# A change to a kernel

A Trainium2 kernel in Tile. Each change is traced through the code before it is run; then its result is given, and at the end why.

## The inputs

From the reference program:

~~~python
D_MODEL = 1024
BATCH = 1
SEQ = 1024
DEPTH = 1
D_MIX = D_MODEL
D_MLSTM = D_MIX // 2
N_MLSTM_HEADS = 4
MLSTM_HEAD_DIM = D_MLSTM // N_MLSTM_HEADS
D_NA = D_MIX - D_MLSTM
N_NA_HEADS = 8
NA_HEAD_DIM = D_NA // N_NA_HEADS
GRID_W = 64
WIN_H_MAX = 8
WIN_W = 16
CHUNK = 128
CONV_W = 3
N_GATE = 4 * N_MLSTM_HEADS
D_FF = 4 * D_MODEL
D_PLE = 256
RMS_EPS = 1e-6
SPLITS = (D_MLSTM, D_MLSTM, D_MLSTM, D_MLSTM, N_GATE, D_NA, D_NA, D_NA)
D_IN_PROJ = sum(SPLITS)
kernel_name = "hybrid_mlstm_natten_block"
_first_inputs = setup_inputs
_narrow_inputs = setup_inputs
~~~

The reference program's inputs, by name, type and shape:

~~~text
x: float32 [1, 1024, 1024]
p: float32 [1, 1, 1024, 256]
norm1_g: float32 [1, 1024]
w_in: float32 [1, 1024, 3600]
conv_w: float32 [1, 3, 1024]
conv_b: float32 [1, 1024]
gate_b: float32 [1, 16]
mlstm_norm_g: float32 [1, 4, 128]
q_norm_g: float32 [1, 8, 64]
k_norm_g: float32 [1, 8, 64]
rpb: float32 [1, 8, 15, 31]
w_out: float32 [1, 1024, 1024]
norm2_g: float32 [1, 1024]
w_ff1: float32 [1, 1024, 4096]
w_ff2: float32 [1, 4096, 1024]
ple_norm_g: float32 [1, 1024]
w_ple_gate: float32 [1, 1024, 1024]
w_ple_up: float32 [1, 256, 1024]
~~~

## The kernel

This version passes the check below. Parts that the changes do not touch are left out, as marked.

~~~python
import numpy as np
import concourse.bacc as _bacc
import concourse.bass as bass
import concourse.tile as tile
from concourse import mybir
from concourse._compat import with_exitstack
from concourse.bass_utils import run_bass_kernel_spmd
F32 = mybir.dt.float32
F32R = mybir.dt.float32r
AF = mybir.ActivationFunctionType
ALU = mybir.AluOpType
PSUM = bass.MemoryType.PSUM
DRAM = bass.MemoryType.DRAM
P = 128
T = 1024
D = 1024
KT = 8
NFILL = 1
NB0 = 3
LAG = 3
FINI = 2
TBJ = (0, 2, 4, 6)
MKEEP = 0
ORD = ('m0', 'n0', 'm1', 'n1', 'm2', 'm3', 'n2', 'n3')
GMC = (0, 2, 3, 4, 5)
FF = 4096
NEG = -1.0e30
EPS = 1e-6
KC0 = (0, 8, 24, 40)
KW = (24, 32, 32, 24)
V_G1, V_G2, V_G3, V_CW, V_CB, V_QG, V_KG = 0, 8, 16, 24, 48, 56, 60
NVEC = 64
C_ID, C_TF, C_TB, C_MF, C_MB, C_BLK, C_CM = 0, 128, 256, 384, 512, 640, 768
NCON = 768 + sum(KW)
@with_exitstack
def tile_block(ctx, tc, xT, pT, w_in, w_out, w_ff1, w_ff2, w_gate, w_up, vecs, gate_b, ng, rpbp, con,
# ... lines 37 to 39 left out
    V, S, G, TE = nc.vector, nc.scalar, nc.gpsimd, nc.tensor
    def dump(name, ap):
        if name in dbg:
            nc.sync.dma_start(dbg[name], ap)
    cp = ctx.enter_context(tc.tile_pool(name="cp", bufs=1))
    big = ctx.enter_context(tc.tile_pool(name="big", bufs=1))
    wp_ctx = tc.tile_pool(name="wp", bufs=2)
    wp = wp_ctx.__enter__()
    dr = ctx.enter_context(tc.tile_pool(name="dr", bufs=1, space=DRAM))
    pmm = ctx.enter_context(tc.tile_pool(name="pmm", bufs=3, space=PSUM))
    def utile(name):
        return big.tile([P, T], F32R, tag="u", bufs=16, name=name)
    def utile32(name):
        return big.tile([P, T], F32, tag="u", bufs=16, name=name)
    def htile(name):
        return big.tile([P, T], F32, tag="h", bufs=8, name=name)
    def mmps(name):
        return pmm.tile([P, 512], F32, tag="mm", name=name)
    vec = cp.tile([P, NVEC], F32, name="vec")
    x_raw = {}
    def vcol(off, j):
        return vec[:, off + j : off + j + 1]
    cn = cp.tile([P, NCON], F32, name="cn")
    ident = cn[:, C_ID : C_ID + P]
    blk = cn[:, C_BLK : C_BLK + P]
    ones = cp.tile([P, P], F32, name="ones")
    V.memset(ones, 1.0)
    epsc = cp.tile([P, 1], F32, name="epsc")
    V.memset(epsc, EPS)
    mhalf = cp.tile([P, 64], F32, name="mhalf")
    V.memset(mhalf, -0.5)
    qgs = cp.tile([P, 4], F32, name="qgs")
    Rb = cp.tile([P, T], F32, name="Rb")
    vd = dr.tile([T, 512], F32, name="vd")
    ogd = dr.tile([T, 512], F32, name="ogd")
    nvd = dr.tile([T, 512], F32, name="nvd")
    qnd = [dr.tile([P, T], F32, name=f"qnd{t}") for t in range(8)]
    upd = [dr.tile([P, T], F32, name=f"upd{e}") for e in range(8)]
    mqd = [dr.tile([P, T], F32, name=f"mqd{t}") for t in range(8)]
    zd = [dr.tile([P, FF // 256, T], F32, name=f"zd{i}") for i in range(3)]
    zd.append(dr.tile([P, FF // 256, 512], F32, name="zd3"))
    Md = dr.tile([P, P], F32, name="Md")
    rnd = [dr.tile([16, P], F32, name=f"rnd{t}") for t in range(8)]
    tabI = [dr.tile([P, 15 * KW[cb]], F32, name=f"tabI{cb}") for cb in range(4)]
    tabU = [dr.tile([P, 15 * KW[cb]], F32, name=f"tabU{cb}") for cb in range(4)]
    last_lo, t_last = [None], [None, None]
    def split(pool, raw, n, tag, name, bufs=None, act_hi=True, lo_eng=None):
        hi = pool.tile([P, n], F32R, tag=tag + "h", name=name + "h", bufs=bufs)
        lo = pool.tile([P, n], F32R, tag=tag + "l", name=name + "l", bufs=bufs)
        if act_hi:
            S.activation(hi, raw, AF.Copy)
        else:
            V.tensor_copy(hi, raw)
        last_lo[0] = (lo_eng or V).tensor_tensor(lo, raw, hi.bitcast(F32), op=ALU.subtract).ins
        return hi, lo
    def load_w(src, kt, n, name, pool=None, tag="w", act_hi=True):
        pool = pool or wp
        raw = pool.tile([P, kt * n], F32, tag=tag + "r", name=name + "r", bufs=3)
        nc.sync.dma_start(raw.rearrange("p (k n) -> p k n", n=n), src)
        hi, lo = split(pool, raw, kt * n, tag, name, act_hi=act_hi)
        v = lambda t: t.rearrange("p (k n) -> p k n", n=n)
        return v(hi), v(lo)
    def wview(w, k0, k1, c0, c1):
        return w[k0 * P : k1 * P, c0:c1].rearrange("(k p) n -> p k n", p=P)
    def passes(ahi, alo, bhi, blo):
        return ((ahi, bhi), (ahi, blo), (alo, bhi))
    def sumsq_to_rstd(acc, cols, name):
        n = len(cols)
        ps = mmps(name + "ps")
        for i in range(n):
            TE.matmul(ps[:, i : i + 1], acc[:, i * P : (i + 1) * P], ones[:, 0:1], start=True, stop=True)
        ms = cp.tile([P, KT], F32, tag="ms", name=name + "ms", bufs=2)
        V.tensor_scalar(ms[:, :n], ps[:, :n], 1.0 / D, EPS, op0=ALU.mult, op1=ALU.add)
        rs = cp.tile([P, KT], F32, tag="rs", name=name + "rs", bufs=2)
        G.tensor_tensor(rs[:, :n], ms[:, :n], mhalf[:, :n], op=ALU.pow)
        return rs
    def bcast_rstd(rs, cols, name, ps_=None):
        for i0 in range(0, len(cols), 4):
            pr = (ps_ or mmps)(f"{name}R{i0}")
            for i in range(i0, i0 + 4):
                TE.matmul(pr[:, (i - i0) * P : (i - i0 + 1) * P], rs[:, i : i + 1].broadcast_to([P, P]), ident,
                          start=True, stop=True)
            S.activation(Rb[:, cols[i0] * P : (cols[i0] + 4) * P], pr, AF.Copy)
    def sw_blocks(j, h1, h2, g1, g2, ta, tb, alloc, B, own):
        def block(nm, src, g):
            hi, lo = alloc(nm, j)
            if g is None:
                t_last[1] = S.activation(hi, src, AF.Copy).ins
                t_last[0] = V.tensor_tensor(lo, src, hi.bitcast(F32), op=ALU.subtract).ins
            else:
                S.activation(hi, src, AF.Copy, scale=g)
                V.scalar_tensor_tensor(lo, src, g, hi.bitcast(F32), op0=ALU.mult, op1=ALU.subtract)
            B[nm, j] = hi, lo
# ... lines 133 to 137 left out
        S.activation(t3, b12, AF.Copy, scale=g1)
        V.scalar_tensor_tensor(t3, b22, g2, t3, op0=ALU.mult, op1=ALU.subtract)
        V.scalar_tensor_tensor(t2, b11, g1, t3, op0=ALU.mult, op1=ALU.add)
# ... lines 141 to 143 left out
        G.tensor_tensor(d1, b12, b11, op=ALU.subtract)
        block("t3", t3, None)
        block("t1", d1, g1)
        V.scalar_tensor_tensor(t4, b21, g2, t2, op0=ALU.mult, op1=ALU.subtract)
        block("t4", t4, None)
    def sw_prep(nm, srcs, s1, E_):
        raw = []
        for f in range(2):
            r = wp.tile([P, T], F32, tag="wr", name=f"{nm}_{f}r", bufs=3)
            nc.sync.dma_start(r.rearrange("p (k n) -> p k n", n=P), srcs[f])
            raw.append(r)
        a11, a12, a21, a22 = raw[0][:, 0:512], raw[0][:, 512:], raw[1][:, 0:512], raw[1][:, 512:]
        w = {}
        def put(t_, n, names, x_):
            hi, lo = split(wp, t_, n, "w", f"{nm}_{x_}")
            v = lambda y_: y_.rearrange("p (s k n) -> p s k n", k=4, n=P)
            for i, y_ in enumerate(names):
                w[y_] = v(hi)[:, i], v(lo)[:, i]
        put(raw[0], T, ("11", "12"), "a")
        E_.tensor_tensor(s1, a21, a22, op=ALU.add)
        E_.tensor_tensor(a21, a11, a21, op=ALU.subtract)
        E_.tensor_tensor(a11, s1, a11, op=ALU.subtract)
        E_.tensor_tensor(a12, a12, a11, op=ALU.subtract)
        put(raw[0], T, ("s2", "s4"), "b")
        put(raw[1], T, ("s3", "22"), "c")
        w["ins"] = last_lo[0]
        put(s1, 512, ("s1",), "d")
        return w
    def sw_prods(nm, w, B, z, part, ps_):
        def prod(an, bn):
            ps = ps_(f"{nm}_{an}_{bn}")
            for j in range(4):
                for i, (x_, y_) in enumerate(passes(w[an][0][:, j], w[an][1][:, j], *B[bn, j])):
                    TE.matmul(ps, x_, y_, start=j == 0 and i == 0, stop=j == 3 and i == 2)
            return ps
        add = lambda o, a, b: V.tensor_tensor(o, a, b, op=ALU.add)
# ... lines 180 to 192 left out
    def ps_mix(pool, tag):
        def ps_(name):
            nps[0] += 1
            return mmps(name) if nps[0] % 8 in (5, 6, 7) else pool.tile([P, 512], F32, tag=tag, name=name)
        return ps_
    uhi, ulo = [], []
    gates = cp.tile([P, KT, 16], F32, name="gates")
    gk = {n: cp.tile([P, 64], F32, name=n) for n in ("aa", "MP", "wpv", "wj", "enm")}
    pj_ctx = tc.tile_pool(name="pj", bufs=2)
    pj = pj_ctx.__enter__()
    ngb = pj.tile([P, 512], F32, name="ngb", bufs=1)
    gbb = pj.tile([P, 16], F32, name="gbb", bufs=1)
    m0p_ctx = tc.tile_pool(name="m0p", bufs=5, space=PSUM)
    m0p = m0p_ctx.__enter__()
    def tok_proj(c0, nm, evac, steps=None):
        ws = [load_w(wview(w_in, k, k + 4, c0, c0 + 256), 4, 256, f"{nm}_{k}") for k in (0, 4)]
        return (steps or tok_steps)(ws, nm, evac)
    def tok_steps(ws, nm, evac):
        for j in range(KT):
            js = slice(j * P, (j + 1) * P)
            ps = mmps(f"{nm}p{j}")
            for k in range(KT):
                wh, wl = ws[k // 4]
                for i, (a, b) in enumerate(passes(uhi[k][:, js], ulo[k][:, js], wh[:, k % 4], wl[:, k % 4])):
                    TE.matmul(ps[:, :256], a, b, start=k == 0 and i == 0, stop=k == KT - 1 and i == 2)
            t_ = pj.tile([P, 256], F32, tag="B", name=f"{nm}t{j}", bufs=3)
            evac(t_, ps[:, :256], j)
            yield
    def tok_halves(ws, nm, evac):
        pss = [(mmps(f"{nm}p{j}") if j > 4 else m0p.tile([P, 512], F32, tag="m0", name=f"{nm}p{j}"))[:, :256] for j in range(KT)]
        for k in range(KT):
            wh, wl = ws[k // 4]
            for j in range(KT):
                js = slice(j * P, (j + 1) * P)
                ps = pss[j]
                for i, (a, b) in enumerate(passes(uhi[k][:, js], ulo[k][:, js], wh[:, k % 4], wl[:, k % 4])):
                    TE.matmul(ps, a, b, start=k == 0 and i == 0, stop=k == KT - 1 and i == 2)
                if k == KT - 1:
                    with tc.issue_after(t_last[1]):
                        evac(pj.tile([P, 256], F32, tag="B", name=f"{nm}t{j}", bufs=3), ps, j)
            yield
    def proj_o(q, steps=None):
        cs = slice(q * 256, (q + 1) * 256)
        def evac(t_, ps, j):
            S.activation(t_, ps, AF.Sigmoid, scale=rs1[:, j : j + 1])
            V.tensor_tensor(t_, t_, ngb[:, cs], op=ALU.mult)
            nc.sync.dma_start(ogd[j * P : (j + 1) * P, cs], t_)
        return tok_proj(1536 + q * 256, f"o{q}", evac, steps)
    def proj_nv(q):
        def evac(t_, ps, j):
            S.activation(t_, ps, AF.Copy, scale=rs1[:, j : j + 1])
            nc.sync.dma_start(nvd[j * P : (j + 1) * P, q * 256 : (q + 1) * 256], t_)
        return tok_proj(3088 + q * 256, f"nv{q}", evac)
    with tc.tile_pool(name="m0", bufs=2) as m0:
        acc = wp.tile([P, T], F32, tag="wl", name="acc")
        def tm_weights(g, interleave=None):
            n = 256 + 16 * (g == 0)
            hi = m0.tile([P, KT, n], F32R, tag="tmh", name=f"tm{g}h")
            lo = m0.tile([P, KT, n], F32R, tag="tml", name=f"tm{g}l")
            def put(ks, cs, raw):
                S.activation(hi[:, ks, cs], raw, AF.Copy)
                V.tensor_tensor(lo[:, ks, cs], raw, hi[:, ks, cs].bitcast(F32), op=ALU.subtract)
            for k in range(0, KT, 2):
                raw = wp.tile([P, 2, 256], F32, tag="wr", name=f"tm{g}r{k}", bufs=3)
                nc.sync.dma_start(raw, wview(w_in, k, k + 2, 1024 + 256 * g, 1280 + 256 * g))
                if interleave:
                    interleave(k)
                    interleave(k + 1)
                put(slice(k, k + 2), slice(0, 256), raw)
                if k == 0 and g == 0:
                    raw = wp.tile([P, KT, 16], F32, tag="wr", name="tmgr", bufs=3)
                    nc.sync.dma_start(raw, wview(w_in, 0, KT, 2048, 2064))
                    put(slice(0, KT), slice(256, 272), raw)
            return hi, lo
        def load_x(k):
            xr = wp.tile([P, T], F32, tag="wh", name=f"xr{k}")
            nc.scalar.dma_start(xr, xT[k * P : (k + 1) * P, :])
            h, l = utile(f"uh{k}"), utile(f"ul{k}")
            S.activation(h, xr, AF.Copy, scale=vcol(V_G1, k))
            V.scalar_tensor_tensor(l, xr, vcol(V_G1, k), h.bitcast(F32), op0=ALU.mult, op1=ALU.subtract)
            if k == 0:
                S.activation(acc, xr, AF.Square)
            else:
                sq = wp.tile([P, T], F32, tag="wl", name=f"sq{k}")
# ... lines 277 to 281 left out
        uph = m0.tile([P, 2, T], F32R, tag="tmh", name="uph")
        upl = m0.tile([P, 2, T], F32R, tag="tml", name="upl")
        for k in range(2):
            prw, urw = (wp.tile([P, T], F32, tag="wr", name=f"{nm}raw{k}", bufs=3) for nm in "pu")
            ph = m0.tile([P, T], F32R, tag="uph", name=f"p{k}h")
            pl = m0.tile([P, T], F32R, tag="upl", name=f"p{k}l")
# ... lines 288 to 297 left out
        for e in range(8):
            up = htile(f"up{e}")
            es = slice(e * P, (e + 1) * P)
            for hf in range(2):
                hs = slice(hf * 512, (hf + 1) * 512)
                ps = m0p.tile([P, 512], F32, tag="m0", name=f"up{e}_{hf}")
                for k in range(2):
                    (wh, wl), (ph, pl) = pu["u", k], pu["p", k]
                    for i, (a, b) in enumerate(passes(wh[:, es], wl[:, es], ph[:, hs], pl[:, hs])):
                        TE.matmul(ps, a, b, start=k == 0 and i == 0, stop=k == 1 and i == 2)
                S.activation(up[:, hs], ps, AF.Copy)
            ups.append(up)
        g0w = tm_weights(0, interleave=load_x)
        for e in range(8):
            nc.gpsimd.dma_start(upd[e], ups[e])
        nc.sync.dma_start(cn, con)
        nc.sync.dma_start(ngb, ng.broadcast_to([P, 512]))
        nc.sync.dma_start(gbb, gate_b.broadcast_to([P, 16]))
        tus = [htile(f"tus{i}") for i in range(2)]
        for t_ in tus:
            G.memset(t_[:, 0:1], 0.0)
        vo = [htile(f"vo{j}") for j in range(4)]
        vt = [vo[j // 2][:, (j % 2) * 512 : (j % 2 + 1) * 512] for j in range(KT)]
        def tm_mm(ps, n, k, w, j, first, last):
            js = slice(j * P, (j + 1) * P)
            for i, (a, b) in enumerate(passes(uhi[k][:, js], ulo[k][:, js], w[0][:, k], w[1][:, k])):
                TE.matmul(ps[:, :n], a, b, start=first and i == 0, stop=last and i == 2)
        def tm_evac(g, j, ps):
            r = rs1[:, j : j + 1]
            S.activation(vt[j][:, g * 256 : g * 256 + 256], ps[:, 0:256], AF.Copy, scale=r)
            if g == 0:
                V.scalar_tensor_tensor(gates[:, j, :], ps[:, 256:272], r, gbb, op0=ALU.mult, op1=ALU.add)
            else:
                nc.scalar.dma_start(vd[j * P : (j + 1) * P, :], vt[j])
        def tables(cb):
            kw = KW[cb]
            co = C_CM + sum(KW[:cb])
            tu = tus[cb // 2][:, (cb % 2) * 480 : (cb % 2) * 480 + 15 * kw].rearrange("p (a b) -> p a b", b=kw)
            c_off = KC0[cb] - 16 * cb + 8
            for h in range(8):
                src = bass.AP(rpbp.tensor, rpbp.offset + h * 15 * 47 + c_off, [[1, 16], [47, 15], [1, kw]])
                nc.scalar.dma_start(tu[h * 16 : (h + 1) * 16], src)
            V.tensor_tensor(tu, tu, cn[:, None, co : co + kw].broadcast_to([P, 15, kw]), op=ALU.add)
            nc.gpsimd.dma_start(tabU[cb], tu.rearrange("p a b -> p (a b)"))
            V.memset(tu[:, 0:3], NEG)
            V.memset(tu[:, 11:15], NEG)
            nc.gpsimd.dma_start(tabI[cb], tu.rearrange("p a b -> p (a b)"))
        pss = [m0p.tile([P, 512], F32, tag="m0", name=f"tmp0_{j}") for j in range(5)]
        pss += [mmps(f"tmp0_{j}") for j in (5, 6)]
        for k in range(KT):
            for j in range(7):
                tm_mm(pss[j], 272, k, g0w, j, k == 0, k == KT - 1)
        rs1 = sumsq_to_rstd(acc, range(KT), "n1")
        pss.append(mmps("tmp0_7"))
        for k in range(KT):
            tm_mm(pss[7], 272, k, g0w, 7, k == 0, k == KT - 1)
        g1w = tm_weights(1)
        for j in range(8):
            tm_evac(0, j, pss[j])
        bcast_rstd(rs1, range(KT), "n1", lambda n_: m0p.tile([P, 512], F32, tag="m0", name=n_))
        o0 = proj_o(0, tok_halves)
        for j in range(KT):
            ps = m0p.tile([P, 512], F32, tag="m0", name=f"tmp1_{j}")
            for k in range(KT):
                tm_mm(ps, 256, k, g1w, j, k == 0, k == KT - 1)
            tm_evac(1, j, ps)
            if j in TBJ:
                tables(TBJ.index(j))
        dump("rs1", rs1)
        dump("gates", gates)
    def run(it, n=None):
        for i, _ in enumerate(it):
            if n is not None and i == n - 1:
                return
    qk_m, na, B1 = {}, {}, {}
    with tc.tile_pool(name="pq", bufs=1) as pq:
        psq = ps_mix(m0p, "m0")
        def t_alloc(nm, j):
            t_ = pq.tile([P, 2, 512], F32R, tag="b", bufs=16, name=f"u{nm}_{j}")
            return t_[:, 0], t_[:, 1]
        def t_blocks(j):
            xs = []
            for s in range(2):
                k = j + 4 * s
                xs.append(htile(f"x{k}"))
                nc.sync.dma_start(xs[s], xT[k * P : (k + 1) * P, :])
                for h_ in range(2):
                    hs = slice(h_ * 512, (h_ + 1) * 512)
                    B1[f"{s + 1}{h_ + 1}", j] = uhi[k][:, hs], ulo[k][:, hs]
            sw_blocks(j, xs[0], xs[1], vcol(V_G1, j), vcol(V_G1, j + 4), htile(f"ta{j}"), htile(f"tb{j}"), t_alloc, B1, False)
        def qk_prep(c):
            pr, na_ = int(ORD[c][1]), ORD[c][0] == "n"
            cols = [(2064 if na_ else 0) + 512 * i + pr * P for i in range(2)]
            s1 = pq.tile([P, 512], F32, tag="s1", name=f"s1q_{c}") if c else s10
            return sw_prep(f"wq{c}", [wview(w_in, 0, 8, c0, c0 + P) for c0 in cols], s1, V if c == 0 else G)
        def finish_m(h, z, E_):
            for isk in range(2):
                t, r = 2 * h + isk, z[isk]
                E_.tensor_tensor(r, r, Rb, op=ALU.mult)
                ct = isk * 4 + h
                y = htile(f"mqk{t}")
                S.activation(y, r, AF.Identity, scale=vcol(V_CW, ct * 3 + 1), bias=vcol(V_CB, ct))
                V.scalar_tensor_tensor(y[:, 1:T], r[:, 0 : T - 1], vcol(V_CW, ct * 3), y[:, 1:T], op0=ALU.mult, op1=ALU.add)
                V.scalar_tensor_tensor(y[:, 0 : T - 1], r[:, 1:T], vcol(V_CW, ct * 3 + 2), y[:, 0 : T - 1], op0=ALU.mult, op1=ALU.add)
                S.activation(r, y, AF.Sigmoid)
                if isk:
                    S.activation(y, y, AF.Copy, scale=P ** -0.5)
                G.tensor_tensor(y, y, r, op=ALU.mult)
                if h >= MKEEP:
                    nc.scalar.dma_start(mqd[t], y)
                else:
                    qk_m[t] = y
        def finish_n(pr, z, E_):
            for isk in range(2):
                t, r = 2 * pr + isk, z[isk]
                E_.tensor_tensor(r, r, Rb, op=ALU.mult)
                nc.scalar.dma_start(qnd[t], r)
                sq = htile(f"nsq{t}")
                S.activation(sq, r, AF.Square)
                na[t] = sq
        def na_ssq(t):
            sq = na[t]
            pss = mmps(f"ns{t}")
            for c in range(8):
                TE.matmul(pss[:, c:16:8], sq[:, c * P : (c + 1) * P], blk[:, 0:P:64], start=True, stop=True)
            ms = cp.tile([P, 16], F32, tag="nms", name=f"nms{t}", bufs=2)
            V.tensor_scalar(ms, pss[:, 0:16], 1.0 / 64, EPS, op0=ALU.mult, op1=ALU.add)
            G.tensor_tensor(ms, ms, mhalf[:, 0:16], op=ALU.pow)
            na[t] = ms
        def na_store(t):
            pst = mmps(f"nt{t}")
            TE.transpose(pst[:16, 0:P], na[t], ident)
            rT = pj.tile([16, P], F32, tag="nrT", name=f"nrT{t}", bufs=1)
            V.tensor_copy(rT, pst[:16, 0:P])
            nc.sync.dma_start(rnd[t], rT)
        def gate_math():
            sc_ = htile("gsc")
            g5 = gates.rearrange("p c (d t h) -> p d t h c", d=2, t=2)
            lf = sc_[0:P, 0:64].rearrange("p (d h c) -> p d h c", d=2, h=4)
            ab = sc_[0:P, 64:128].rearrange("p (d h c) -> p d h c", d=2, h=4)
# ... lines 438 to 441 left out
            V.scalar_tensor_tensor(ab, lf, -1.0, lf, op0=ALU.mult, op1=ALU.max)
            S.activation(ab, ab, AF.Exp, scale=-1.0)
            V.tensor_scalar(wv_, ab, 1.0, None, op0=ALU.add)
            V.reciprocal(rc_.rearrange("p d h c -> p (d h c)"), wv_.rearrange("p d h c -> p (d h c)"))
# ... lines 446 to 484 left out
            MP = gk["MP"]
# ... lines 486 to 498 left out
            MW = sc_[0:P, 896:1024]
# ... lines 500 to 508 left out
            V.tensor_tensor(enm, bcum, Mt, op=ALU.add)
            S.activation(enm, enm, AF.Exp, scale=-1.0)
            V.tensor_tensor(MW[:, 64:128], MP, Mt, op=ALU.subtract)
            S.activation(MW[:, 64:128], MW[:, 64:128], AF.Exp)
            yield
            gps4 = mmps("gps4")
            TE.transpose(gps4[:, 0:P], MW, ident)
            MT_ = pj.tile([P, P], F32, name="MT_", bufs=1)
            V.tensor_copy(MT_, gps4[:, 0:P])
# ... lines 518 to 522 left out
        s10 = htile("s1q_0")[:, 0:512]
        for j in range(4):
            t_blocks(j)
        run(o0, 4)
        w = qk_prep(0)
        run(o0)
        gm = gate_math()
        zs = {}
        def finish_qk(c):
            (finish_m if ORD[c][0] == "m" else finish_n)(int(ORD[c][1]), zs.pop(c), G if c < 7 else V)
        todo = []
        for c in range(8):
            z = zs[c] = htile(f"zq{c}"), htile(f"zk{c}")
            sw_prods(f"q{c}", w, B1, z, 0, psq)
            if c:
                with tc.issue_after(w["ins"]):
                    finish_qk(c - 1)
            if c in GMC:
                next(gm, None)
            if c > 1 and ORD[c - 2][0] == "n":
                t = 2 * int(ORD[c - 2][1])
                na_ssq(t)
                todo.append(t)
            sw_prods(f"q{c}", w, B1, z, 1, psq)
            if c > 1 and ORD[c - 2][0] == "n":
                na_ssq(t + 1)
                todo.append(t + 1)
# ... lines 550 to 554 left out
        finish_qk(7)
# ... lines 556 to 558 left out
    m1p_ctx = tc.tile_pool(name="m1p", bufs=1, space=PSUM)
    m1p = m1p_ctx.__enter__()
    with tc.tile_pool(name="m1", bufs=2) as m1:
        heads = {}
        def mlstm_front(h):
            for t in (2 * h, 2 * h + 1):
                if t not in qk_m:
                    qk_m[t] = htile(f"mq{t}")
                    nc.sync.dma_start(qk_m[t], mqd[t])
            q, k = qk_m[2 * h], qk_m[2 * h + 1]
            y = htile(f"y{h}")
            G.memset(y[:, 0:1], 0.0)
            cs = lambda c: slice(c * P, (c + 1) * P)
            vh = m1.tile([P, 8, 130], F32, tag="vh", name=f"vh{h}")
            nc.sync.dma_start(vh[:, :, 0:P], vd[:, cs(h)].rearrange("(c p) e -> p c e", p=P))
            G.memset(vh[:, :, P:130], 1.0)
            Es, qw = [], []
            for d_ in range(2):
                o = d_ * 32 + h * 8
                row = lambda r_: Md[r_ : r_ + 8, :].rearrange("c l -> (c l)")[None, :].broadcast_to([P, T])
                mb = m1.tile([P, 8, P], F32, tag="mb", name=f"mb{h}_{d_}", bufs=4)
                mbf = mb.rearrange("p c l -> p (c l)")
                nc.sync.dma_start(mbf, row(o))
                w = m1.tile([P, 8, P], F32, tag="qw", name=f"qw{h}_{d_}", bufs=4)
                wf = w.rearrange("p c l -> p (c l)")
                nc.sync.dma_start(wf, row(64 + o))
                msk = cn[:, C_MB : C_MB + P] if d_ else cn[:, C_MF : C_MF + P]
                (G if h else V).tensor_tensor(mb, mb, msk[:, None, :].broadcast_to([P, 8, P]), op=ALU.add)
                for c in range(8):
                    S.activation(mb[:, c], mb[:, c], AF.Exp, scale=-1.0, bias=aa[:, o + c : o + c + 1])
                V.tensor_tensor(wf, wf, q, op=ALU.mult)
                Es.append(mb)
                qw.append(w)
            heads[h] = y, vh, Es, qw, q, k
        def mlstm_front2(h):
            y, vh, Es, qw, q, k = heads[h]
            cs = lambda c: slice(c * P, (c + 1) * P)
            kt = m1.tile([P, 8, P], F32, tag="kt", name=f"kt{h}")
            for g in range(2):
                pt = m1p.tile([P, 4, P], F32, tag="t", name=f"pt{h}_{g}")
                for c in range(4):
                    TE.transpose(pt[:, c], k[:, cs(4 * g + c)], ident)
                S.activation(kt[:, 4 * g : 4 * g + 4], pt, AF.Copy)
                pS = m1p.tile([P, 4, P], F32, tag="s", name=f"pS{h}_{g}")
                for c in range(4):
                    TE.matmul(pS[:, c], k[:, cs(4 * g + c)], q[:, cs(4 * g + c)], start=True, stop=True)
                for d_ in range(2):
                    e = Es[d_][:, 4 * g : 4 * g + 4]
                    V.tensor_tensor(e, pS, e, op=ALU.mult)
            heads[h] = y, vh, Es, qw, kt
        def mlstm_sweeps(h):
            y, vh, Es, qw, kt = heads.pop(h)
            hh = m1.tile([P, 8, P], F32, tag="hh", name=f"hh{h}", bufs=2)
            ms = m1.tile([P, 8], F32, tag="hms", name=f"hms{h}")
            st = [None, None]
            seen = set()
            for i in range(8):
                if i == FINI and h:
                    with tc.issue_after(pe_last.ins), tc.issue_after(dve_last.ins):
                        mlstm_finish(h - 1)
                for d_ in range(2):
                    o = d_ * 32 + h * 8
                    c = 7 - i if d_ else i
                    C = st[d_]
                    col = slice(o + c, o + c + 1)
                    num = m1p.tile([P, 129], F32, tag="num", name=f"num{h}_{d_}_{c}", bufs=2)
                    if i:
                        TE.matmul(num, qw[d_][:, c], C, start=True, stop=False)
                    pe_last = TE.matmul(num, Es[d_][:, c], vh[:, c, 0:129], start=i == 0, stop=True)
                    if i < 7:
                        wv = m1.tile([P, 129], F32, tag="wv", name=f"wv{h}_{d_}_{c}", bufs=3)
                        G.tensor_scalar(wv, vh[:, c, 0:129], wj[:, col], 1.0, op0=ALU.mult, op1=ALU.mult)
                        kv = m1p.tile([P, 129], F32, tag="kv", name=f"kv{h}_{d_}_{c}", bufs=1)
                        TE.matmul(kv, kt[:, c], wv, start=True, stop=True)
                        Cn = m1.tile([P, 129], F32, tag="C", name=f"C{h}_{d_}_{c}", bufs=4)
                        if i:
                            V.scalar_tensor_tensor(Cn, C, wpv[:, col], kv, op0=ALU.mult, op1=ALU.add)
                        else:
                            V.tensor_copy(Cn, kv)
                        st[d_] = Cn
                    den = m1.tile([P, 2], F32, tag="den", name=f"den{h}_{d_}_{c}", bufs=4)
                    V.tensor_tensor(den[:, 0:1], num[:, P : P + 1], enm[:, col], op=ALU.max)
                    V.scalar_tensor_tensor(den[:, 0:1], num[:, P : P + 1], -1.0, den[:, 0:1], op0=ALU.mult, op1=ALU.max)
                    dve_last = V.reciprocal(den[:, 1:2], den[:, 0:1])
                    if c not in seen:
                        seen.add(c)
                        S.activation(hh[:, c], num[:, 0:P], AF.Copy, scale=den[:, 1:2])
                    else:
                        V.scalar_tensor_tensor(hh[:, c], num[:, 0:P], den[:, 1:2], hh[:, c], op0=ALU.mult, op1=ALU.add)
                        sq = m1.tile([P, P], F32, tag="hsq", name=f"hsq{h}_{c}", bufs=2)
                        S.activation(sq, hh[:, c], AF.Square, accum_out=ms[:, c : c + 1])
            V.tensor_scalar(ms, ms, 1.0 / P, EPS, op0=ALU.mult, op1=ALU.add)
            rs = m1.tile([P, 8], F32, tag="hrs", name=f"hrs{h}")
            G.tensor_tensor(rs, ms, mhalf[:, 0:8], op=ALU.pow)
            heads[-1 - h] = y, rs, hh
        def mlstm_finish(h):
            y, rs, hh = heads.pop(-1 - h)
            ogs = m1.tile([P, 8, P], F32, tag="ogs", name=f"ogs{h}", bufs=1)
            nc.sync.dma_start(ogs, ogd[:, h * P : (h + 1) * P].rearrange("(c p) e -> p c e", p=P))
            for g in range(2):
                pt = m1p.tile([P, 4, P], F32, tag="t", name=f"py{h}_{g}")
                for c in range(4 * g, 4 * g + 4):
                    V.scalar_tensor_tensor(hh[:, c], hh[:, c], rs[:, c : c + 1], ogs[:, c], op0=ALU.mult, op1=ALU.mult)
                    TE.transpose(pt[:, c - 4 * g], hh[:, c], ident)
                S.activation(y[:, g * 512 : (g + 1) * 512], pt.rearrange("p c l -> p (c l)"), AF.Copy)
            y_m.append(y)
            dump(f"y{h}", y)
        mlstm_front(0)
        nv0 = proj_nv(0)
        run(nv0, 4)
        na_ssq(4)
        run(nv0)
        mlstm_front2(0)
        na_ssq(5)
        mlstm_front(1)
        o1 = proj_o(1)
        for h in range(4):
# ... lines 676 to 679 left out
            if h < 3:
                mlstm_front2(h + 1)
                run(o1, 3)
# ... lines 683 to 695 left out
    with tc.tile_pool(name="m2", bufs=2) as m2, tc.tile_pool(name="m2p", bufs=2, space=PSUM) as m2p:
# ... lines 697 to 703 left out
        def load_vw(pr):
            vw = m2.tile([P, 4, 4, P], F32, tag="vw", name=f"vw{pr}")
            for cb in range(4):
                kw = KW[cb]
                for rc in range(4):
                    nc.sync.dma_start(vw[0 : 4 * kw, rc, cb, :],
                                      nv3[rc * 4 : rc * 4 + 4, KC0[cb] : KC0[cb] + kw, pr * P : (pr + 1) * P])
            return vw
        def unit_order(t_, rb):
            v = t_.rearrange("p (b r c i) -> p b c r i", b=2, r=8, c=4)[:, rb]
            return v[:, :, ::-1, ::-1]
# ... lines 715 to 717 left out
        TQ = (nc.sync, nc.gpsimd)
        def natten_pair(pr):
            vw = load_vw(pr)
            qr = m2.tile([P, T], F32, tag="nraw", name=f"qr{pr}")
            kr = m2.tile([P, T], F32, tag="nraw", name=f"kr{pr}")
            for t, raw in ((2 * pr, qr), (2 * pr + 1, kr)):
                nc.sync.dma_start(raw, qnd[t])
                rb_ = m2.tile([P, T], F32, tag="nrn", name=f"nrb{t}", bufs=1)
# ... lines 726 to 728 left out
            kh = m2.tile([P, T], F32R, tag="kh", name=f"kh{pr}", bufs=1)
            kl = m2.tile([P, T], F32R, tag="kl", name=f"kl{pr}", bufs=1)
            qh = m2.tile([P, 8, P], F32R, tag="qh", name=f"qh{pr}", bufs=1)
            ql = m2.tile([P, 8, P], F32R, tag="ql", name=f"ql{pr}", bufs=1)
# ... lines 733 to 740 left out
            for rb in range(2):
                pv = m2p.tile([P, 4, P], F32, tag="pv", name=f"pv{pr}_{rb}", bufs=1)
                for cb in range(4):
# ... lines 744 to 746 left out
                    tab = m2.tile([P, 2, 384], F32, tag="tab", name=f"tab{pr}_{u}", bufs=3)
# ... lines 748 to 756 left out
                    for s in range(2):
                        hp = slice(64 * s, 64 * s + 64)
                        sc = m2p.tile([P, 12, kw], F32, tag="sc", name=f"sc{pr}_{u}_{s}")
# ... lines 760 to 763 left out
                        st = m2.tile([P, 4], F32, tag="st", name=f"st{pr}_{u}_{s}", bufs=4)
# ... lines 765 to 769 left out
                        pt = m2p.tile([P, 3, P], F32, tag="pt", name=f"pt{pr}_{u}_{s}")
                        for j in range(3):
                            TE.transpose(pt[: 4 * kw, j], pb[:, j * 4 * kw : (j + 1) * 4 * kw], ident)
                        pT = m2.tile([P, 3, P], F32, tag="pT", name=f"pT{pr}_{u}_{s}", bufs=2)
# ... lines 774 to 789 left out
        def out_proj(k0, k1):
            nk = k1 - k0
            for e0 in range(0, 8, 2):
                wh, wl = load_w(wview(w_out, k0, k1, e0 * P, (e0 + 2) * P), nk, 2 * P, f"wo{k0}_{e0}")
                for e in (e0, e0 + 1):
                    hres.append(htile(f"h{e}"))
                    nc.sync.dma_start(hres[e], xT[e * P : (e + 1) * P, :])
                    ec = slice((e - e0) * P, (e - e0 + 1) * P)
                    for half in range(2):
                        out_part(e, half, k0, wh[:, :, ec], wl[:, :, ec], mmps)
        def out_part(e, half, k0, wh, wl, ps_):
            nk = wh.shape[1]
            hs = slice(half * 512, (half + 1) * 512)
            ps = ps_(f"op{k0}_{e}_{half}")
            for k in range(nk):
                for i, (a, b) in enumerate(passes(wh[:, k], wl[:, k], yhi[k0 + k][:, hs], ylo[k0 + k][:, hs])):
                    TE.matmul(ps, a, b, start=k == 0 and i == 0, stop=k == nk - 1 and i == 2)
            V.tensor_tensor(hres[e][:, hs], hres[e][:, hs], ps, op=ALU.add)
        def out_w(j, k0, k1):
            nk = k1 - k0
            raw = wp.tile([P, 2, nk, P], F32, tag="wr", name=f"wo{k0}_{j}r", bufs=3)
            for s in range(2):
                e = j + 4 * s
                nc.sync.dma_start(raw[:, s], wview(w_out, k0, k1, e * P, (e + 1) * P))
            wh, wl = split(wp, raw.rearrange("p s k n -> p (s k n)"), 2 * nk * P, "w", f"wo{k0}_{j}")
            v = lambda t_: t_.rearrange("p (s k n) -> p s k n", s=2, n=P)
            return v(wh), v(wl)
        def out_pair(j, k0, w, ps_):
            for s in range(2):
                for half in range(2):
                    out_part(j + 4 * s, half, k0, w[0][:, s], w[1][:, s], ps_)
# ... lines 821 to 829 left out
    NC_ = FF // 256
    NB = 17
    ffp_ctx = tc.tile_pool(name="ffp", bufs=5, space=PSUM)
    ffp = ffp_ctx.__enter__()
    ps_ = ps_mix(ffp, "ff")
    with tc.tile_pool(name="ff1", bufs=1) as ff1:
        B = {}
        acc2 = utile32("acc2")
        def sq_acc(acc, src, name):
            sq = utile32(name)
            S.activation(sq, src, AF.Square)
            G.tensor_tensor(acc, acc, sq, op=ALU.add)
        def b_alloc(nm, j):
            if len(B) < NB:
                t_ = ff1.tile([P, 2, 512], F32R, tag="b", bufs=NB, name=f"b{nm}_{j}")
            else:
                t_ = utile(f"b{nm}_{j}").rearrange("p (a b) -> p a b", a=2)
            return t_[:, 0], t_[:, 1]
        def blocks(j):
            h1, h2 = hres[j], hres[j + 4]
            sw_blocks(j, h1, h2, vcol(V_G2, j), vcol(V_G2, j + 4), utile32(f"ta{j}_"), utile32(f"tb{j}_"), b_alloc, B, True)
            for i, t_ in enumerate((h1, h2)):
                if j == 0 and i == 0:
                    S.activation(acc2, t_, AF.Square)
                else:
                    sq_acc(acc2, t_, f"sq2_{j}_{i}")
        def prep(c):
            s1 = ff1.tile([P, 512], F32, tag="s1", name=f"s1_{c}")
            return sw_prep(f"w1_{c}", [wview(w_ff1, 0, 8, (2 * c + f) * P, (2 * c + f + 1) * P) for f in range(2)],
                           s1, V if c == 0 else G)
        def ff2_early(c):
            return zsplit(utile32(f"zr2_{c}"), utile(f"zh2_{c}"), utile(f"zl2_{c}"), zd[2][:, c]), w2_blocks(2, c)
        zt = {}
        sk, dv = {}, []
        def w2raw(i, c, rows, e0, e1, pool, tag, bufs):
            raw = pool.tile([P, T], F32, tag=tag, name=f"w2r{i}_{c}", bufs=bufs)
            n = e1 - e0
            for s, f in enumerate(rows):
                nc.sync.dma_start(raw[:, s * n : (s + 1) * n], w_ff2[f * P : (f + 1) * P, e0:e1])
            return raw
        def w2_blocks(i, c):
            wr = wp, "wr", 3
            if i == 0:
# ... lines 873 to 881 left out
                hl = wp.tile([P, T], F32R, tag="wh", name=f"w2h0_{c}"), wp.tile([P, T], F32R, tag="wl", name=f"w2l0_{c}")
# ... lines 883 to 893 left out
            return split(wp, src, T, "w", f"w2_{i}_{c}")
        def zsplit(raw, hi, lo, src):
            nc.sync.dma_start(raw, src)
            S.activation(hi, raw, AF.Copy)
            dv.append(V.tensor_tensor(lo, raw, hi.bitcast(F32), op=ALU.subtract).ins)
            return hi, lo
        def products(c, w, part):
            if part == 0:
                zt[c] = utile32(f"z{c}_0"), utile32(f"z{c}_1")
            sw_prods(f"p{c}", w, B, zt[c], part, ps_)
# ... lines 904 to 911 left out
            def put(i, s, src):
                nc.scalar.dma_start(zd[i][:, c, s * 512 : (s + 1) * 512], src)
# ... lines 914 to 950 left out
    with tc.tile_pool(name="ff2", bufs=2) as ff2:
        acc3, hg3 = {}, {}
        ADD = {"P1": ((0, 0), (0, 1), (1, 0), (1, 1)), "P2": ((0, 0),), "P3": ((0, 1),), "P4": ((1, 0),),
               "P5": ((0, 1), (1, 1)), "P6": ((0, 1), (1, 0), (1, 1)), "P7": ((1, 0), (1, 1))}
        def zload(i, c):
            t_ = [ff2.tile([P, T], dt, tag=x_, name=f"{x_}{i}_{c}") for x_, dt in (("zr", F32), ("zh", F32R), ("zl", F32R))]
            return zsplit(*t_, zd[i][:, 2 * c : 2 * c + 2].rearrange("p c t -> p (c t)") if i == 3 else zd[i][:, c])
        def step(i, c):
            with tc.issue_after(dv[-LAG]):
                return zload(i, c), w2_blocks(i, c)
        ev = []
        def ff2_sweep(i, nxt, names, ops, between, nadd):
# ... lines 963 to 979 left out
            for k, n in enumerate(names):
                for e in range(4):
                    src = ps[n, e]
                    if len(ADD[n]) > 1:
                        src = ff2.tile([P, 512], F32, tag=("gp", "up", "sq", "acc")[e], name=f"ev{n}_{e}")
# ... lines 985 to 990 left out
        def add_h(t, r, e, src):
            o = hres[4 * r + e][:, t * 512 : (t + 1) * 512]
            V.tensor_tensor(o, o, src, op=ALU.add)
        def norm_half(hf, e0=0, e1=8):
            hs = slice(hf * 512, (hf + 1) * 512)
            if e0 == 0:
                acc3[hf] = ff2.tile([P, 512], F32, tag="acc", name=f"acc3_{hf}")
            for e in range(e0, e1):
# ... lines 999 to 1005 left out
                else:
                    sq = ff2.tile([P, 512], F32, tag="sq", name=f"sq3_{hf}_{e}")
# ... lines 1008 to 1010 left out
        def gate_w(e):
            src, nm = wview(w_gate, 0, 8, e * P, (e + 1) * P), f"wg{e}"
            raw = wp.tile([P, T], F32, tag="wr", name=nm + "r", bufs=3)
            nc.sync.dma_start(raw.rearrange("p (k n) -> p k n", n=P), src)
            hl = split(wp, raw, T, "w", nm) if e < 2 else split(ff2, raw, T, "z", nm) if e < 4 else split(ff2, raw, T, "g", nm, bufs=4)
            gw[e] = [t_.rearrange("p (k n) -> p k n", n=P) for t_ in hl]
        def gate_mm(e, hf):
            ps = ps_(f"g{hf}_{e}")
            for k in range(KT):
                b = hg3[hf, k]
                for i, (x_, y_) in enumerate(passes(gw[e][0][:, k], gw[e][1][:, k], b[:, 0], b[:, 1])):
                    TE.matmul(ps, x_, y_, start=k == 0 and i == 0, stop=k == KT - 1 and i == 2)
            return ps
        def gate_evac(e, hf, ps):
            hs = slice(hf * 512, (hf + 1) * 512)
            up = ff2.tile([P, 512], F32, tag="up", name=f"up{hf}_{e}")
            nc.sync.dma_start(up, upd[e][:, hs])
            t_ = ff2.tile([P, 512], F32, tag="gp", name=f"gp{hf}_{e}")
            V.tensor_tensor(t_, ps, Rb[:, hs], op=ALU.mult)
            S.activation(t_, t_, AF.Sigmoid)
            V.tensor_tensor(t_, t_, up, op=ALU.mult)
            V.tensor_tensor(hres[e][:, hs], hres[e][:, hs], t_, op=ALU.add)
            nc.sync.dma_start(outT[e * P : (e + 1) * P, hs], hres[e][:, hs])
        GE = (4, 5, 6, 7, 2, 3, 0, 1)
# ... lines 1035 to 1073 left out
    for cb in range(4):
# ... lines 1075 to 1080 left out
def _pack(x, p, norm1_g, w_in, conv_w, conv_b, gate_b, mlstm_norm_g, q_norm_g, k_norm_g, rpb,
# ... lines 1082 to 1088 left out
    C = np.ascontiguousarray
# ... lines 1090 to 1096 left out
def kernel(**inputs):
    arrays = _pack(**inputs)
    nc = _bacc.Bacc("TRN2", target_bir_lowering=False, num_devices=1)
    aps = [
        nc.dram_tensor(n, v.shape, mybir.dt.from_np(v.dtype), kind="ExternalInput").ap()
        for n, v in arrays.items()
    ]
    outT = nc.dram_tensor("outT", (D, T), F32, kind="ExternalOutput").ap()
    with tile.TileContext(nc) as tc:
        tile_block(tc, *aps, outT)
    r = run_bass_kernel_spmd(nc, [arrays], core_ids=[0])
    return np.ascontiguousarray(r.results[0]["outT"].T)[None]
~~~

## The check

Each version is built for the chip and then run in the instruction-level simulator with its race detector on. The run must end, and the outputs must be finite and agree with the reference within bounds. A version can fail by a data race, a semaphore race, a deadlock, NaN or inf, wrong values, a read of memory that it has not written, or a refusal by the build. The simulator fills memory that was never written with NaN and refuses most reads of bytes that still belong to an earlier tile. Tile gives a tile its slot at its first write; tiles of one tag take their slots in the order in which the code first writes them, while other ready work may be reordered; a deadlock over slots is found when the kernel is built. The race detector takes semaphore waits and drains, with what follows from them, as order. Queue order serves between TensorE's matmuls and transposes, except in the row-tile case below; on another engine it does not order a compute instruction's write after an earlier compute instruction's read, whatever the distance. It also counts as data races, when nothing orders them, two engines on one PSUM bank and 32-partition quadrant, reads included; two matmuls from different row tiles of one tiling mode into one bank and quadrant; and two Pool instructions in which different Q7 cores both read or both write the same 16 partitions, the cores being counted from each operand's start partition. A wait on an engine's compute instruction covers its earlier compute instructions. Most reads of SBUF or PSUM bytes last written under another tensor's name are refused, padding included.

## Change 1, to the kernel above

~~~diff
--- before.py
+++ after.py
@@ -19,7 +19,7 @@
 NB0 = 3
 LAG = 3
 FINI = 2
-TBJ = (0, 2, 4, 6)
+TBC = (2, 4)
 MKEEP = 0
 ORD = ('m0', 'n0', 'm1', 'n1', 'm2', 'm3', 'n2', 'n3')
 GMC = (0, 2, 3, 4, 5)
@@ -228,8 +228,7 @@
                 for i, (a, b) in enumerate(passes(uhi[k][:, js], ulo[k][:, js], wh[:, k % 4], wl[:, k % 4])):
                     TE.matmul(ps, a, b, start=k == 0 and i == 0, stop=k == KT - 1 and i == 2)
                 if k == KT - 1:
-                    with tc.issue_after(t_last[1]):
-                        evac(pj.tile([P, 256], F32, tag="B", name=f"{nm}t{j}", bufs=3), ps, j)
+                    evac(pj.tile([P, 256], F32, tag="B", name=f"{nm}t{j}", bufs=3), ps, j)
             yield
     def proj_o(q, steps=None):
         cs = slice(q * 256, (q + 1) * 256)
@@ -245,22 +244,20 @@
         return tok_proj(3088 + q * 256, f"nv{q}", evac)
     with tc.tile_pool(name="m0", bufs=2) as m0:
         acc = wp.tile([P, T], F32, tag="wl", name="acc")
-        def tm_weights(g, interleave=None):
-            n = 256 + 16 * (g == 0)
-            hi = m0.tile([P, KT, n], F32R, tag="tmh", name=f"tm{g}h")
-            lo = m0.tile([P, KT, n], F32R, tag="tml", name=f"tm{g}l")
+        def g0_weights(interleave):
+            hi = m0.tile([P, KT, 272], F32R, tag="tmh", name="g0h")
+            lo = m0.tile([P, KT, 272], F32R, tag="tml", name="g0l")
             def put(ks, cs, raw):
                 S.activation(hi[:, ks, cs], raw, AF.Copy)
                 V.tensor_tensor(lo[:, ks, cs], raw, hi[:, ks, cs].bitcast(F32), op=ALU.subtract)
             for k in range(0, KT, 2):
-                raw = wp.tile([P, 2, 256], F32, tag="wr", name=f"tm{g}r{k}", bufs=3)
-                nc.sync.dma_start(raw, wview(w_in, k, k + 2, 1024 + 256 * g, 1280 + 256 * g))
-                if interleave:
-                    interleave(k)
-                    interleave(k + 1)
+                raw = wp.tile([P, 2, 256], F32, tag="wr", name=f"g0r{k}", bufs=3)
+                nc.sync.dma_start(raw, wview(w_in, k, k + 2, 1024, 1280))
+                interleave(k)
+                interleave(k + 1)
                 put(slice(k, k + 2), slice(0, 256), raw)
-                if k == 0 and g == 0:
-                    raw = wp.tile([P, KT, 16], F32, tag="wr", name="tmgr", bufs=3)
+                if k == 0:
+                    raw = wp.tile([P, KT, 16], F32, tag="wr", name="g0rg", bufs=3)
                     nc.sync.dma_start(raw, wview(w_in, 0, KT, 2048, 2064))
                     put(slice(0, KT), slice(256, 272), raw)
             return hi, lo
@@ -307,62 +304,34 @@
                         TE.matmul(ps, a, b, start=k == 0 and i == 0, stop=k == 1 and i == 2)
                 S.activation(up[:, hs], ps, AF.Copy)
             ups.append(up)
-        g0w = tm_weights(0, interleave=load_x)
+        g0w = g0_weights(load_x)
         for e in range(8):
             nc.gpsimd.dma_start(upd[e], ups[e])
         nc.sync.dma_start(cn, con)
         nc.sync.dma_start(ngb, ng.broadcast_to([P, 512]))
         nc.sync.dma_start(gbb, gate_b.broadcast_to([P, 16]))
-        tus = [htile(f"tus{i}") for i in range(2)]
-        for t_ in tus:
-            G.memset(t_[:, 0:1], 0.0)
-        vo = [htile(f"vo{j}") for j in range(4)]
-        vt = [vo[j // 2][:, (j % 2) * 512 : (j % 2 + 1) * 512] for j in range(KT)]
-        def tm_mm(ps, n, k, w, j, first, last):
+        def g0_mm(ps, k, j):
             js = slice(j * P, (j + 1) * P)
-            for i, (a, b) in enumerate(passes(uhi[k][:, js], ulo[k][:, js], w[0][:, k], w[1][:, k])):
-                TE.matmul(ps[:, :n], a, b, start=first and i == 0, stop=last and i == 2)
-        def tm_evac(g, j, ps):
-            r = rs1[:, j : j + 1]
-            S.activation(vt[j][:, g * 256 : g * 256 + 256], ps[:, 0:256], AF.Copy, scale=r)
-            if g == 0:
-                V.scalar_tensor_tensor(gates[:, j, :], ps[:, 256:272], r, gbb, op0=ALU.mult, op1=ALU.add)
-            else:
-                nc.scalar.dma_start(vd[j * P : (j + 1) * P, :], vt[j])
-        def tables(cb):
-            kw = KW[cb]
-            co = C_CM + sum(KW[:cb])
-            tu = tus[cb // 2][:, (cb % 2) * 480 : (cb % 2) * 480 + 15 * kw].rearrange("p (a b) -> p a b", b=kw)
-            c_off = KC0[cb] - 16 * cb + 8
-            for h in range(8):
-                src = bass.AP(rpbp.tensor, rpbp.offset + h * 15 * 47 + c_off, [[1, 16], [47, 15], [1, kw]])
-                nc.scalar.dma_start(tu[h * 16 : (h + 1) * 16], src)
-            V.tensor_tensor(tu, tu, cn[:, None, co : co + kw].broadcast_to([P, 15, kw]), op=ALU.add)
-            nc.gpsimd.dma_start(tabU[cb], tu.rearrange("p a b -> p (a b)"))
-            V.memset(tu[:, 0:3], NEG)
-            V.memset(tu[:, 11:15], NEG)
-            nc.gpsimd.dma_start(tabI[cb], tu.rearrange("p a b -> p (a b)"))
+            for i, (a, b) in enumerate(passes(uhi[k][:, js], ulo[k][:, js], g0w[0][:, k], g0w[1][:, k])):
+                TE.matmul(ps[:, :272], a, b, start=k == 0 and i == 0, stop=k == KT - 1 and i == 2)
+        def v_evac(q):
+            def evac(t_, ps, j):
+                S.activation(t_, ps, AF.Copy, scale=rs1[:, j : j + 1])
+                nc.sync.dma_start(vd[j * P : (j + 1) * P, q * 256 : (q + 1) * 256], t_)
+            return evac
         pss = [m0p.tile([P, 512], F32, tag="m0", name=f"tmp0_{j}") for j in range(5)]
         pss += [mmps(f"tmp0_{j}") for j in (5, 6)]
         for k in range(KT):
             for j in range(7):
-                tm_mm(pss[j], 272, k, g0w, j, k == 0, k == KT - 1)
+                g0_mm(pss[j], k, j)
         rs1 = sumsq_to_rstd(acc, range(KT), "n1")
         pss.append(mmps("tmp0_7"))
         for k in range(KT):
-            tm_mm(pss[7], 272, k, g0w, 7, k == 0, k == KT - 1)
-        g1w = tm_weights(1)
+            g0_mm(pss[7], k, 7)
+        v1 = tok_proj(1280, "v1", v_evac(1), tok_halves)
         for j in range(8):
-            tm_evac(0, j, pss[j])
-        bcast_rstd(rs1, range(KT), "n1", lambda n_: m0p.tile([P, 512], F32, tag="m0", name=n_))
-        o0 = proj_o(0, tok_halves)
-        for j in range(KT):
-            ps = m0p.tile([P, 512], F32, tag="m0", name=f"tmp1_{j}")
-            for k in range(KT):
-                tm_mm(ps, 256, k, g1w, j, k == 0, k == KT - 1)
-            tm_evac(1, j, ps)
-            if j in TBJ:
-                tables(TBJ.index(j))
+            v_evac(0)(pj.tile([P, 256], F32, tag="B", name=f"v0t{j}", bufs=3), pss[j][:, :256], j)
+            V.scalar_tensor_tensor(gates[:, j, :], pss[j][:, 256:272], rs1[:, j : j + 1], gbb, op0=ALU.mult, op1=ALU.add)
         dump("rs1", rs1)
         dump("gates", gates)
     def run(it, n=None):
@@ -388,7 +357,7 @@
         def qk_prep(c):
             pr, na_ = int(ORD[c][1]), ORD[c][0] == "n"
             cols = [(2064 if na_ else 0) + 512 * i + pr * P for i in range(2)]
-            s1 = pq.tile([P, 512], F32, tag="s1", name=f"s1q_{c}") if c else s10
+            s1 = pq.tile([P, 512], F32, tag="s1", name=f"s1q_{c}")
             return sw_prep(f"wq{c}", [wview(w_in, 0, 8, c0, c0 + P) for c0 in cols], s1, V if c == 0 else G)
         def finish_m(h, z, E_):
             for isk in range(2):
@@ -430,6 +399,23 @@
             rT = pj.tile([16, P], F32, tag="nrT", name=f"nrT{t}", bufs=1)
             V.tensor_copy(rT, pst[:16, 0:P])
             nc.sync.dma_start(rnd[t], rT)
+        def tables(tp):
+            tus = htile(f"tus{tp}")
+            G.memset(tus[:, 0:1], 0.0)
+            for cb in (2 * tp, 2 * tp + 1):
+                table(cb, tus[:, (cb % 2) * 480 : (cb % 2) * 480 + 15 * KW[cb]].rearrange("p (a b) -> p a b", b=KW[cb]))
+        def table(cb, tu):
+            kw = KW[cb]
+            co = C_CM + sum(KW[:cb])
+            c_off = KC0[cb] - 16 * cb + 8
+            for h in range(8):
+                src = bass.AP(rpbp.tensor, rpbp.offset + h * 15 * 47 + c_off, [[1, 16], [47, 15], [1, kw]])
+                nc.scalar.dma_start(tu[h * 16 : (h + 1) * 16], src)
+            V.tensor_tensor(tu, tu, cn[:, None, co : co + kw].broadcast_to([P, 15, kw]), op=ALU.add)
+            nc.gpsimd.dma_start(tabU[cb], tu.rearrange("p a b -> p (a b)"))
+            V.memset(tu[:, 0:3], NEG)
+            V.memset(tu[:, 11:15], NEG)
+            nc.gpsimd.dma_start(tabI[cb], tu.rearrange("p a b -> p (a b)"))
         def gate_math():
             sc_ = htile("gsc")
             g5 = gates.rearrange("p c (d t h) -> p d t h c", d=2, t=2)
@@ -520,12 +506,12 @@
             dump("Mt", Mt)
             dump("MP", MP)
             dump("bcum", bcum)
-        s10 = htile("s1q_0")[:, 0:512]
+        run(v1, 4)
         for j in range(4):
             t_blocks(j)
-        run(o0, 4)
         w = qk_prep(0)
-        run(o0)
+        bcast_rstd(rs1, range(KT), "n1")
+        run(v1)
         gm = gate_math()
         zs = {}
         def finish_qk(c):
@@ -552,6 +538,8 @@
                 na_store(todo.pop(0))
             if c + 1 < 8:
                 w = qk_prep(c + 1)
+            if c in TBC:
+                tables(TBC.index(c))
         finish_qk(7)
     m0p_ctx.__exit__(None, None, None)
     y_m = []
@@ -671,6 +659,7 @@
         mlstm_front2(0)
         na_ssq(5)
         mlstm_front(1)
+        o0 = proj_o(0)
         o1 = proj_o(1)
         for h in range(4):
             mlstm_sweeps(h)
@@ -679,7 +668,7 @@
                 na_ssq(7)
             if h < 3:
                 mlstm_front2(h + 1)
-                run(o1, 3)
+                run(o0, 5) if h == 0 else (run(o0), run(o1, 3)) if h == 1 else run(o1)
             if h < 2:
                 mlstm_front(h + 2)
             if h == 1:
~~~

### Trace

1. The diff, in order.
- `TBJ` becomes `TBC = (2, 4)`, a list of trips over `c`.
- `tok_halves` loses `tc.issue_after(t_last[1])` around `evac`.
- `tm_weights` becomes `g0_weights`: only the first 256 v columns plus 16 gate columns, tags `tmh`, `tml`, `wr`.
- `tus`, `vo`, `tm_mm`, `tm_evac` and the early `tables` go. `g0_mm` and `v_evac` come, using `pj` tag `B`, `gates` and `vd`.
- The second v half becomes `v1 = tok_proj(1280, ...)` with `tok_halves`. `bcast_rstd` and `o0` leave this place.
- `s1q_0` moves from tag `h` to `pq` tag `s1`.
- `tables`/`table` now run in the qk loop, one `h` tile per call.
- The prologue drives `v1` and calls `bcast_rstd(rs1, ..., "n1")` on tag `mm`.
- `o0 = proj_o(0)` is created after `mlstm_front(1)` and driven between heads; `o1` is driven on a new schedule.

2. g0 weights and matmuls. For k = 0, 2, 4, 6 the raw tile is [128, 2, 256]. `put(slice(k, k+2), slice(0, 256), raw)` fills 256 columns, and the trip k = 0 also fills 256:272 for all eight k. `g0_mm` reads `g0w[0][:, k]`, 272 columns, all written. Output is 272 fp32, 1088 bytes, inside one 2 KiB bank. `start` falls on k = 0, i = 0 and `stop` on k = 7, i = 2. Each `pss[j]` owns its bank, so interleaving j does not clear another group's bits.

3. Is `vd` fully written before it is read? `v_evac(0)` writes columns 0:256 for j = 0..7, rows j*128 to j*128+127. `v_evac(1)` writes columns 256:512 through `tok_halves`, at k = 7, for all eight j. `run(v1, 4)` performs k = 0..3: `run` returns at i = 3. `run(v1)` then resumes with k = 4..7. The matching weights are `w_in` columns 1280:1536. `mlstm_front` reads `vd[:, cs(h)]` only after the qk section. The v data is whole, and `gates` gets its eight rows from columns 256:272 as before.

4. PSUM at the handover. `pss` holds five `m0` banks and three `mm` banks; `sumsq_to_rstd` takes one `mm` bank before `tmp0_7`, giving four `mm` tiles over three slots. Slot order is tmp0_5, tmp0_6, n1ps, tmp0_7; none has to wait on a later one. The evacuations of all eight precede the eight tiles of `v1`, so those can take the slots in turn.

5. Can `bcast_rstd` deadlock? After `run(v1, 4)`, tiles j = 5, 6, 7 hold all three `mm` slots with k = 4..7 outstanding. `bcast_rstd` first writes an `mm` tile in code before `run(v1)`. Its slot is freed by the evacuations of `v1`, which read `rs1`, not `Rb`. The remaining `v1` matmuls write tiles that already have slots and need only `uhi`, `ulo` and the weight pair of `ws[1]`. They are ready work and may overtake the blocked broadcast; no edge leads from the broadcast back to them. No cycle is visible there.

6. Weight slots in the same region. `ws[0]` and `ws[1]` of `v1` hold both `wh` slots. `qk_prep(0)` writes its `a` split after `ws[0]` is finished with k = 3; its `b` split needs `ws[1]`, released by k = 7. Those matmuls do not need the `b` split. `bcast_rstd` writes `Rb` before `finish_m` first multiplies by it, at c = 1. `ident` comes from `cn`, loaded earlier.

7. `tables` at c = 2 and c = 4. `TBC.index(2)` is 0, so cb = 0, 1; index(4) is 1, so cb = 2, 3. Widths are 15*24 = 360 and 15*32 = 480, at offsets 0 and 480: the second ends at 960, then 840 for cb = 3. All inside 1024 columns. Each region is loaded in 8 groups of 16 partitions, 128 in all, before `V.tensor_tensor`. The memsets after the `tabU` DMA are write-after-read, which Tile orders. The tile depends on `rpbp` and `cn` alone, so its `h` slot comes back without help from later products. Column 0 is memset and then overwritten. All eight `tabI`/`tabU` tiles are written.

8. The `h` count for the added tile at c = 2: `gsc`, z2 (two), two `nsq`, and remnants of z1, plus `tus0`. That fits around eight, and `tus` frees itself. `sw_blocks` and `gate_math` are partly left out, so an exact count cannot be formed. No loop through `tus` shows.

9. Now `o0`. Who writes `ogd` columns 0:256, and when? Only the `evac` of `proj_o(0)`: `nc.sync.dma_start(ogd[j * P : (j + 1) * P, cs], t_)` with `cs` 0:256. `tok_steps` yields once per j. Creating `o0` loads weights and emits no j.
- h = 0: `mlstm_sweeps(0)` runs; `if i == FINI and h` is false. Then `run(o0, 5)` returns at i = 4, having emitted j = 0..4, rows 0..639.
- h = 1: `mlstm_sweeps(1)` runs first. At i = 2, `mlstm_finish(0)` is called.
- `mlstm_finish(0)` issues `nc.sync.dma_start(ogs, ogd[:, 0:128].rearrange("(c p) e -> p c e", p=P))`, all 1024 rows.
- Only after the sweep does `run(o0)` emit j = 5, 6, 7, rows 640..1023.

10. Does anything else write rows 640..1023 of columns 0:128 sooner? `o1` writes columns 256:512. The old `o0` ran in the qk prologue and is deleted there. Two lines after `mlstm_sweeps(h)` are left out, but they are unchanged and sit after the sweep, and before the change `o0` was exhausted by then; a drive of it there is not to be supposed. Can the scheduler move j = 5..7 forward? Dependencies follow the traced order: the read is traced first, so the later writes must wait for it as write-after-read. The issue_after edges on `mlstm_finish` reach back to sweep instructions, not to the projection.

11. Effect. `ogs[:, 5:8]` takes bytes of DRAM nobody has written, so NaN in the simulator. `V.scalar_tensor_tensor(hh[:, c], ..., ogs[:, c], ...)` for c = 5, 6, 7 would carry it into `y0`. The read itself comes first.

12. Remaining place: `o1`. `run(o1, 3)` at h = 1 and `run(o1)` at h = 2 complete eight j before `mlstm_finish(2)` in `mlstm_sweeps(3)`. That half is in time. `mlstm_finish(1)`, in sweep 2, finds `o0` complete. The `wh` slots for `o1` wait until `o0` ends, and `o0` does not need `o1`.

13. Weighing. The slot reorderings of steps 5, 6 and 8 carry small doubt about a build deadlock. The read in `mlstm_finish(0)` of three eighths of its `ogd` rows before any write is certain on every schedule. The forecast is a read of memory never written, with NaN in the output as the alternative form of the same fault.

Verdict before the run: it reads memory that it has not written, or goes out of bounds (chance of passing: 4 in 100).

### Result

The version produced NaN or inf.

~~~text
NonfiniteError: ogd_80 has 49152 nan elements, 37.5%
~~~

## Trying a fix

Steps 9 to 11 of the trace found this fault. `ogd_80` names the `ogd` data read by `mlstm_finish(0)`: its 49152 NaN elements are 3 * 128 * 128, rows 640 to 1023 of one head's 128 columns, and 37.5% is three row blocks of eight.

~~~diff
--- before.py
+++ after.py
@@ -669,5 +669,5 @@
             if h < 3:
                 mlstm_front2(h + 1)
-                run(o0, 5) if h == 0 else (run(o0), run(o1, 3)) if h == 1 else run(o1)
+                run(o0) if h == 0 else run(o1, 3) if h == 1 else run(o1)
             if h < 2:
                 mlstm_front(h + 2)
~~~

All eight blocks of `o0` are now written before `mlstm_sweeps(1)` reads `ogd` through `mlstm_finish(0)`. `o1` keeps its place and ends before `mlstm_finish(2)`. No tile is added and first-write order changes only for three `mm` and three `B` tiles, which their own evacuations and stores free. The remaining risk is a fault that the NaN stop hid, for instance in the moved tables or in left-out lines; it weighs little. Chance of passing: 90 in 100.

The patched version passed the check.

The pass confirms that storing all of `o0` at h = 0 closes the fault, and no second fault showed in the check; the patched version was not run on a chip. The one-line patch cures the order and silences nothing. It gives up the placement of blocks j = 5, 6, 7 between the sweeps of heads 1 and 2. Driving all of `o0` before `mlstm_sweeps(0)` would also put the writes first, untested.

## Why change 1 failed

The rule that decides the case comes from the code and the stated check: a read traced before the writes of its rows does not wait for them, and the simulator fills unwritten memory with NaN. Before the change, `run(o0)` ended in the qk prologue, so columns 0:256 of `ogd` were whole before any head's sweep. A chip would be harmed: the code gates head 0 by whatever DRAM held in those rows (not run).

The trace in hindsight. The trace had the cause right and the kind of failure not: step 9 decided it, finding j = 5, 6, 7 emitted after `mlstm_finish(0)`, and step 11 named c = 5, 6, 7. Step 13 is false in "The forecast is a read of memory never written": the run reported NaN, which that step kept only as "the alternative form of the same fault". Steps 5, 6 and 8 left slot doubts; the changed version reached the simulator, so the build found no deadlock there, and the patched version passed. Step 8's fit "around eight" was a guess, with `sw_blocks` and `gate_math` partly left out. Step 10 set aside two left-out lines, and the failing run agrees with its reading: the three last row blocks were still unwritten at the read. Step 12's finding that `o1` is in time holds in the patched version, which leaves its schedule alone.

To carry over. When a generator that writes a DRAM buffer is driven in pieces between loop trips, count the blocks emitted before each read of the buffer and check that they cover all that it reads, including readers called inside a trip for the previous head.
